# A change to a kernel

A Trainium2 kernel in raw Bass. Each change is traced through the code before it is run; then its result is given, and at the end why.

## The inputs

From the reference program:

~~~python
D_MODEL = 1024
BATCH = 1
SEQ = 256
DEPTH = 1
N_MEM = 256
EPS = 1e-5
NEG = -1e30
BIG = 1e30
N_HEADS_A = 8
N_KV_A = 2
HG_A = N_HEADS_A // N_KV_A
DH_A = 64
CMP_BLOCK = 32
CMP_STRIDE = 16
SUB_PER_CMP = CMP_BLOCK // CMP_STRIDE
SLC_BLOCK = 64
SUB_PER_SLC = SLC_BLOCK // CMP_STRIDE
N_SEL = 16
WINDOW = 512
PHI_HIDDEN = 128
Q_BLOCK = 64
N_HEADS_B = 4
DH_B = 128
CONV_K = 4
CHUNK = 64
NSA_Q = N_HEADS_A * DH_A
NSA_KV = N_KV_A * DH_A
NSA_GATES = 3 * N_HEADS_A
M_INNER = N_HEADS_B * DH_B
IN_COLS = NSA_Q + 6 * NSA_KV + NSA_GATES + 2 * M_INNER + 2 * N_HEADS_B + 2 * D_MODEL
N_HEADS_X = 4
DH_X = D_MODEL // N_HEADS_X
N_EXPERTS = 32
TOP_K = 4
D_FF = D_MODEL
SWIGLU_LIMIT = 7.0
SWIGLU_ALPHA = 1.702
MOE_BLOCK = 256
kernel_name = 'hybrid_nsa_mlstm_moe_block'
~~~

The reference program's inputs, by name, type and shape:

~~~text
x: float32 [1, 256, 1024]
mem: float32 [1, 256, 1024]
g_mix: float32 [1, 1024]
w_in: float32 [1, 1024, 4384]
pe_cmp_k: float32 [1, 32, 64]
pe_cmp_v: float32 [1, 32, 64]
w_phi1_k: float32 [1, 2048, 128]
w_phi2_k: float32 [1, 128, 64]
w_phi1_v: float32 [1, 2048, 128]
w_phi2_v: float32 [1, 128, 64]
w_conv: float32 [1, 4, 512]
b_conv: float32 [1, 512]
w_q_m: float32 [1, 4, 128, 128]
w_k_m: float32 [1, 4, 128, 128]
w_v_m: float32 [1, 4, 128, 128]
b_i: float32 [1, 4]
b_f: float32 [1, 4]
mh_gain: float32 [1, 512]
skip_m: float32 [1, 512]
w_up_a: float32 [1, 512, 1024]
w_up_b: float32 [1, 512, 1024]
w_o_mix: float32 [1, 1024, 1024]
g_x: float32 [1, 1024]
g_mem: float32 [1, 1024]
w_q_x: float32 [1, 1024, 1024]
w_k_x: float32 [1, 1024, 1024]
w_v_x: float32 [1, 1024, 1024]
w_o_x: float32 [1, 1024, 1024]
g_ffn: float32 [1, 1024]
w_router: float32 [1, 1024, 32]
b_router: float32 [1, 32]
w_gu: float32 [1, 32, 1024, 2048]
b_gu: float32 [1, 32, 2048]
w_down: float32 [1, 32, 1024, 1024]
b_down: float32 [1, 32, 1024]
g_final: float32 [1024]
~~~

## The kernel

This version passes the check below. Parts that the changes do not touch are left out, as marked.

~~~python
from contextlib import ExitStack
import concourse.bass as bass
from concourse import mybir
F32 = mybir.dt.float32
I32 = mybir.dt.int32
ALU = mybir.AluOpType
ACT = mybir.ActivationFunctionType
AX = mybir.AxisListType
P = 128
T = 256
TT = T // P
D = 1024
C = D // P
EPS = 1e-5
NEG = -1e30
HA, DA = 8, 64
PAIRS = HA // 2
CMP_BLOCK, CMP_STRIDE = 32, 16
NCMP = T // CMP_STRIDE - 1
CW = 16
HM, DM = 4, 128
HX = 4
NE, TOPK = 32, 4
SLOTS = 64
MORE = T // SLOTS - 1
NBLK = NE + T * TOPK // SLOTS - 1
BCOL = 48
# ... lines 28 to 34 left out
GW = XM0 - KW0
GCOL = GW + 2 * HM
R_MIX, R_X, R_MEM, R_FFN, R_BC, R_WC, R_GAIN, R_SKIP, R_PEK, R_PEV = 0, 8, 16, 24, 32, 36, 52, 56, 64, 96
SLOT_N = 6
# ... lines 39 to 45 stand in the diff
DMAS = {"kwg": 2, "phik": 2, "phiv": 2}
EXPERT_PIECES = ["gu0", "gu1", "gu2", "gu3", "dn0", "dn1"]
HEADS = 5
FILL = [("ga", n) for n in range(4)] + [("gb", n) for n in range(4)] + \
       [("kx", n) for n in range(4)] + [("vx", n) for n in range(4)]
# ... lines 51 to 57 stand in the diff
            g += [f"ta{h - 1}", f"tb{h - 1}"]
        if h < HA:
            g += [f"sc{h}_0", f"sc{h}_1"] + filler_names(h)[:1]
# ... lines 61 to 76 left out
    for h in range(1, HX):
        g += [f"pt{h}", f"ox{h - 1}"]
    g += [f"ox{HX - 1}"]
# ... lines 80 to 86 stand in the diff
        at[name] = (b, uses[b])
        uses[b] += 1
    return at
AT = placed_groups()
YB = 0
GBK, UBK, XBK, ZBK = 4, 5, 6, 7
def program(nc, A, out):
    ctx = ExitStack()
    with ctx:
        def sb(name, shape, dt=F32):
            return ctx.enter_context(nc.sbuf_tensor(name, shape, dt))
        def sem(name):
            return ctx.enter_context(nc.semaphore(name))
        ps = ctx.enter_context(nc.psum_tensor("ps", [P, BANKS, 512], F32))
        ring = sb("ring", [P, SLOT_N, SLOT_W])
        r_x = sb("r_x", [P, TT * D])
        r_odd = [sb(f"r_odd{j}", [P, SLOT_W]) for j in range(4)]
        r_gbx = sb("r_gbx", [P, 1672 + SLOT_W])
        r_odd.append(r_gbx[:, 1672:1672 + SLOT_W])
        r_at, r_mem = r_odd[0][:, 0:TT * D], r_odd[0][:, TT * D:SLOT_W]
        r_tp, r_hT = r_odd[1][:, 0:2 * HM * T], r_odd[1][:, 2 * HM * T:SLOT_W]
# ... lines 108 to 111 left out
        r_gb = r_gbx[:, 0:C * T]
# ... lines 113 to 117 left out
        r_p = r_tp[:, HM * T:2 * HM * T]
        r_dm = sb("r_dm", [P, 2 * 2 * T])
        kskw = r_at[:, 0:4 * T].rearrange("p (b g t) -> p b g t", b=2, g=2)
        vsvw = r_at[:, 4 * T:6 * T].rearrange("p (b t e) -> p b t e", b=2, t=TT)
        kcvc = r_at[:, 6 * T:8 * T].rearrange("p (b t) -> p b t", b=2)
# ... lines 123 to 138 left out
        def small(n):
            small_at[0] += n
            assert small_at[0] <= 512
            return sm[:, small_at[0] - n:small_at[0]]
        ss, msq, std, rstd = small(8), small(8), small(8), small(8)
# ... lines 144 to 157 left out
        hst = small(8)
        brow = small(NE)
        cst2 = small(16)
        lnm = small(8)
# ... lines 162 to 167 stand in the diff
        mem_tok = r_mem.rearrange("p (t d) -> p t d", t=TT)
        vx = mem_tok
        xs = r_xs.rearrange("p (t d) -> p t d", t=TT)
        mqk = r_xs.rearrange("p (h k t) -> p h k t", h=HM, k=2)
        hT = r_hT.rearrange("p (c t) -> p c t", c=C)
# ... lines 173 to 186 left out
        gmix = kcvc[0:C, 0, 0:P]
        so = r_so.rearrange("p (t d) -> p t d", t=TT)
        xm = r_xm.rearrange("p (h t) -> p h t", h=HM)
# ... lines 190 to 192 left out
        hs = r_tmp.rearrange("p (t h e) -> p t h e", t=TT, h=HM)
        blocks = r_dm[:, 0:2 * CMP_BLOCK * NCMP].rearrange("p (k s j) -> p k s j", k=2, s=CMP_BLOCK)
# ... lines 195 to 200 stand in the diff
        junk = {"mix": r_hT, "mem": r_memT, "x": r_xs, "ffn": r_xs}
        lg = r_gb[:, 0:64].rearrange("p (t e) -> p t e", t=TT)
        lgm = r_gb[:, 64:128].rearrange("p (t e) -> p t e", t=TT)
        top = r_gb[:, 128:144].rearrange("p (t e) -> p t e", t=TT)
        mask = r_gb[:, 144:208].rearrange("p (t e) -> p t e", t=TT)
        gexp = r_gb[:, 208:272].rearrange("p (t e) -> p t e", t=TT)
        gate = r_gb[:, 272:336].rearrange("p (t e) -> p t e", t=TT)
        gsum = r_gb[:, 336:340]
# ... lines 209 to 211 left out
        cnt = r_gb[0:NE, 864:865]
# ... lines 213 to 215 left out
        rank = r_gb[0:NE, 928:928 + MORE]
# ... lines 217 to 224 left out
        lge = r_gb[:, 1608:1672].rearrange("p (t e) -> p t e", t=TT)
        pos_b = r_kx[:, 1536:1536 + TT * BCOL].rearrange("p (t b) -> p t b", t=TT)
        gate_b = r_kx[:, 1536 + TT * BCOL:1536 + 2 * TT * BCOL].rearrange("p (t b) -> p t b", t=TT)
# ... lines 228 to 231 left out
        gfin = r_xmc[:, 0:D]
        odd_slot = [r_odd[j].rearrange("p (k n) -> p k n", k=2 if j < 4 else 4) for j in range(HEADS)]
# ... lines 234 to 242 left out
        placeg = r_dm[:, 256:512].rearrange("p (t s) -> p t s", t=TT)
        scat = r_dm[:, 512:768]
        loaded = [sem(f"loaded{i}") for i in range(SLOT_N)]
        freed = [sem(f"freed{i}") for i in range(SLOT_N)]
# ... lines 247 to 253 stand in the diff
        odd_freed = [sem(f"odd_freed{j}") for j in range(HEADS)]
        consts, p_chain = sem("consts"), sem("p_chain")
        v_chain, a_chain = sem("v_chain"), sem("a_chain")
        sq_done, msq_ready = sem("sq_done"), sem("msq_ready")
        std_ready, xs_ready = sem("std_ready"), sem("xs_ready")
        gate_e, blk_ready, gelu_in = sem("gate_e"), sem("blk_ready"), sem("gelu_in")
        gelu_e, gelu_done = sem("gelu_e"), sem("gelu_done")
        fabs_ready, softp_ready = sem("fabs_ready"), sem("softp_ready")
        rows_ready, em_done = sem("rows_ready"), sem("em_done")
        conv_ready, silu_e, xc_ready = sem("conv_ready"), sem("silu_e"), sem("xc_ready")
        cm_in, cm_e, cm_done = sem("cm_in"), sem("cm_e"), sem("cm_done")
        s_max, s_exp = sem("s_max"), sem("s_exp")
        s_fac, s_prob = sem("s_fac"), sem("s_prob")
# ... lines 267 to 273 stand in the diff
        g_limited, sig_done, h_ready = sem("g_limited"), sem("sig_done"), sem("h_ready")
# ... lines 275 to 282 stand in the diff
        for n, name in enumerate(PIECES):
            s = n % SLOT_N
            dmas[s] += DMAS.get(name, 1)
            slot_of[name], need[name] = s, 16 * dmas[s]
        eslot = {name: (len(PIECES) + j) % SLOT_N for j, name in enumerate(EXPERT_PIECES)}
        def bank(name):
            return ps[:, AT[name][0], :]
        def drained_of(eng, name):
            b, turn = AT[name]
            eng.wait_ge(drained[b], turn + 1)
        def filled_of(eng, name):
            b, turn = AT[name]
            eng.wait_ge(filled[b], turn + 1)
        def is_block(i, n):
            return isinstance(i, int) and i == n
        def wslot(name, rows_, width):
            return ring[:, slot_of[name], 0:rows_ * width].rearrange("p (c n) -> p c n", c=rows_)
# ... lines 300 to 302 left out
        gu_dram = A["w_gu"].rearrange("l e (j p k) n -> (l e) j p k n", k=2, p=P)
        dn_dram = A["w_down"].rearrange("l e (j p k) n -> (l e) j p k n", k=4, p=P)
        more = slice(NE, NE + 16)
# ... lines 306 to 315 stand in the diff
                if n >= SLOT_N:
                    filled_of(sp, LAST_USE[PIECES[n - SLOT_N]])
                w8 = wslot(name, C, 512)
# ... lines 319 to 327 left out
                elif name in ("phik", "phiv"):
                    w = wslot(name, CMP_BLOCK, P)
                    src = A["w_phi1_" + name[-1]][0].rearrange("(s d) n -> d s n", d=DA)
# ... lines 331 to 383 left out
            def odd_half(e, j, k):
                sp.dma_start(odd_slot[j][:, k], gu_dram[e, j][:, k]).then_inc(odd_loaded[j], 16)
            def odd_piece(e, j):
                sp.dma_start(odd_slot[j], gu_dram[e, j] if j < 4 else dn_dram[e, j - 4]).then_inc(odd_loaded[j], 16)
            def odd_heads(p):
                for j in range(HEADS):
                    sp.wait_ge(odd_freed[j], p)
                    odd_piece(p * 2 + 1, j)
            def even_heads(p):
                for j in range(HEADS):
                    sp.wait_ge(freed[eslot[EXPERT_PIECES[j]]], p)
                    expert_piece(p * 2, j)
            def others(i):
                for j in range(HEADS, 6):
                    sp.wait_ge(freed[eslot[EXPERT_PIECES[j]]], i)
                    expert_piece(i, j)
# ... lines 400 to 407 left out
            odd_piece(1, 4)
            filled_of(sp, "ox3")
# ... lines 410 to 416 stand in the diff
            even_heads(1)
            others(1)
            for p in (1, 2):
# ... lines 420 to 422 left out
                others(p * 2 + 1)
            with sp.Fori(3, NE // 2 - 1) as p:
                others(p * 2)
# ... lines 426 to 434 stand in the diff
            drained_of(sp, "meta")
            nblk = sp.value_load(cnt_i[0:1, 0:1], min_val=NE, max_val=NBLK)
            with sp.If(nblk > NE):
                with sp.Fori(NE, nblk) as i:
                    e = sp.value_load(cnt_i[0:1, bass.ds(i - (NE - 1), 1)], min_val=0, max_val=NE - 1)
                    for j in range(6):
# ... lines 441 to 449 stand in the diff
            def link(ins):
                count[0] += 1
                ins.then_inc(p_chain, 1)
                pool.wait_ge(p_chain, count[0])
# ... lines 454 to 462 left out
            link(pool.affine_select(out=ident[:], in_=ident[:], compare_op=ALU.not_equal, fill=1.0, base=0,
                                    pattern=[[-1, P]], channel_multiplier=1))
            pool.affine_select(out=causal[:, P:T], in_=causal[:, P:T], compare_op=ALU.is_ge, fill=NEG, base=0,
# ... lines 466 to 471 stand in the diff
                last = pool.affine_select(out=mmaskc[:, t], in_=ones[:, 0:CW], compare_op=ALU.is_ge, fill=0.0,
                                          base=P * t - (CMP_BLOCK - 1), pattern=[[-CMP_STRIDE, CW]],
                                          channel_multiplier=1)
# ... lines 475 to 482 left out
            for q in range(4):
                link(pool.affine_select(out=blksel4[:, 0:NE], in_=blksel4[:, 0:NE], compare_op=ALU.not_equal, fill=1.0,
                                        base=-q * NE, pattern=[[-1, NE]], channel_multiplier=1))
            pool.affine_select(out=strict, in_=ones[:], compare_op=ALU.is_gt, fill=0.0, base=0,
                               pattern=[[1, T]], channel_multiplier=-1).then_inc(consts, 1)
        @block.scalar
        def _(act):
            count = [0]
            def link(ins):
                count[0] += 1
                ins.then_inc(a_chain, 1)
                act.wait_ge(a_chain, count[0])
            def squares(n, name, src, prefix=None):
                for t in range(TT):
                    if prefix:
                        drained_of(act, f"{prefix}0_{t}")
                        drained_of(act, f"{prefix}1_{t}")
                    nc.scalar.activation(junk[name][:, t * D:(t + 1) * D], src[:, t], ACT.Square,
                                         accum_out=ss[:, 2 * n + t:2 * n + t + 1]).then_inc(sq_done, 1)
                act.wait_ge(msq_ready, n + 1)
                nc.scalar.activation(std[:, 2 * n:2 * n + 2], msq[:, 2 * n:2 * n + 2], ACT.Sqrt).then_inc(std_ready, 1)
            def gained(name, dst, g0, n):
                filled_of(act, name)
                b, _ = AT[name]
                for j in range(2):
                    last = nc.scalar.activation(dst[:, 2 * n + j], bank(name)[:, j * T:(j + 1) * T], ACT.Copy,
                                                scale=vT[:, g0 + 2 * n + j:g0 + 2 * n + j + 1])
                last.then_inc(drained[b], 1)
            def copy(name, dst, src, func=ACT.Copy, **kw):
                filled_of(act, name)
# ... lines 513 to 522 stand in the diff
            act.wait_ge(mem_loaded, 32)
            squares(1, "mem", mem_tok)
            copy("q0", qT[:, 0:2], bank("q0").rearrange("p (c t) -> p c t", c=2))
# ... lines 526 to 528 left out
            for half in range(2):
                for g in range(2):
                    nc.scalar.activation(kskw[half * DA:(half + 1) * DA, 1, g], bank("kwvw")[g * DA:(g + 1) * DA, 0:T],
# ... lines 532 to 541 stand in the diff
            act.wait_ge(conv_ready, 1)
            nc.scalar.activation(r_xc, r_tmp, ACT.Tanh, scale=0.5).then_inc(silu_e, 1)
            drained_of(act, "vec")
# ... lines 545 to 548 left out
            nc.scalar.activation(hid2, hid2, ACT.Tanh, scale=0.7978845608028654).then_inc(gelu_e, 1)
# ... lines 550 to 553 left out
            nc.scalar.activation(emcol, cmcol[:, 1], ACT.Exp, scale=-1.0).then_inc(em_done, 1)
# ... lines 555 to 623 left out
            def cross_scale(h):
                act.wait_ge(cx_inv, h + 1)
                for t in range(TT):
                    j = 2 * (h % 2) + t
                    last = nc.scalar.activation(px[h // 2][:, j], px[h // 2][:, j], ACT.Copy,
                                                scale=rinvx[:, 2 * h + t:2 * h + t + 1])
# ... lines 630 to 641 left out
            act.dma_start(wr, A["w_router"][0].rearrange("(c p) e -> p c e", p=P)).then_inc(wr_loaded, 16)
# ... lines 643 to 648 left out
            square_root_table()
            squares(3, "ffn", x_tok, "ro")
            act.wait_ge(r_top, 1)
# ... lines 652 to 680 stand in the diff
            def begin(name):
                b, turn = AT[name]
                if turn:
                    pe.wait_ge(drained[b], turn)
                return ps[:, b, :]
            def end(name, ins):
                ins.then_inc(filled[AT[name][0]], 1)
            def weights(name):
                pe.wait_ge(loaded[slot_of[name]], need[name])
# ... lines 690 to 696 left out
            def feature_group(name, ws, src, kk=C, ready=None):
                o = begin(name)
                for j, w in enumerate(ws):
                    for k in range(kk):
                        if ready and j == 0:
                            ready(k)
                        last = mm(o[:, j * T:(j + 1) * T], w(k), src[:, k, :], start=(k == 0), stop=(k == kk - 1))
                return last
            def token_part(o, w, n, src, t, ready=None):
                for k in range(C):
                    if ready:
                        ready(k)
                    last = mm(o, src[:, k, t * P:(t + 1) * P], w[:, k, 0:n], start=(k == 0), stop=(k == C - 1))
                return last
            def stationary(w, j):
                return lambda k: w[:, k, j * P:(j + 1) * P]
            def chunks_of(prefix):
                return lambda k: drained_of(pe, f"{prefix}{k // 2}")
            pe.wait_ge(consts, 1)
            pe.wait_ge(gmix_loaded, 16)
            end("gmix", nc.tensor.transpose(begin("gmix")[:, 0:C], gmix, ident[0:C, 0:C]))
            pe.wait_ge(xs_ready, 2)
# ... lines 719 to 726 left out
            end("vec", nc.tensor.transpose(begin("vec")[:, 0:P], vrow, ident[:]))
# ... lines 728 to 734 left out
            weights("kwg")
            w = wslot("kwg", C, GCOL)
            feature_group("kwvw", [stationary(w, 0)], hT)
# ... lines 738 to 757 stand in the diff
            oo = [begin("cmpA"), begin("cmpB")]
            wk, wv = wslot("phik", CMP_BLOCK, P), wslot("phiv", CMP_BLOCK, P)
# ... lines 760 to 767 left out
            pe.wait_ge(xs_ready, 4)
# ... lines 769 to 774 left out
            drained_of(pe, "cmpB")
# ... lines 776 to 995 left out
                cross_turn(h)
                cross_values(h - 1)
# ... lines 998 to 1006 stand in the diff
                    b = YB + 2 * t + n
# ... lines 1008 to 1014 stand in the diff
            mm(o[:, NE:2 * NE], strict[:, P:T], mask[:, 0], start=True, stop=False)
            end("slot", mm(o[:, NE:2 * NE], strict[:, 0:P], mask[:, 1], start=False, stop=True))
# ... lines 1017 to 1028 left out
            def scatter():
                for t in range(TT):
                    for n in range(2):
# ... lines 1032 to 1038 stand in the diff
                              skip_group_check=True)
                return last
            def slots_by_expert():
                o = begin("pos")
                mm(o[0:NE, 0:T], mask[:, 0], strict, start=True, stop=False)
                mm(o[0:NE, P:T], mask[:, 1], strict[:, 0:P], start=False, stop=True)
                for t in range(TT):
# ... lines 1046 to 1051 stand in the diff
                        mm(o[q * NE:(q + 1) * NE, t * P:(t + 1) * P], gate[:, t], ident[:], start=True, stop=True)
                for t in range(TT):
                    last = mm(o[0:NE, T:T + 1], mask[:, t], ones[:, 0:1], start=(t == 0), stop=(t == 1))
# ... lines 1055 to 1072 left out
            def down_biases():
                drained_of(pe, "cnt")
                for half in range(2):
                    if half:
                        pe.wait_ge(half_biased, 4)
                    for t in range(TT):
                        for n in range(2):
# ... lines 1080 to 1085 stand in the diff
                    return lambda k, a: odd_slot[j][:, k, a:a + 512]
                s = eslot[EXPERT_PIECES[j]]
                pe.wait_ge(loaded[s], uses * 16 + (16 * dmas[s] + 16))
                w = ring[:, s].rearrange("p (k n) -> p k n", k=2 if j < 4 else 4)
                return lambda k, a: w[:, k, a:a + 512]
            def biases():
                for b in range(2):
                    for n in range(2):
                        q = 2 * b + n
                        mm(ps[n * SLOTS:(n + 1) * SLOTS, GBK + b, :], cur[q * NE:(q + 1) * NE, :],
# ... lines 1096 to 1103 stand in the diff
                    last.then_inc(odd_freed[j] if odd and j < HEADS else freed[eslot[EXPERT_PIECES[j]]], 1)
                    after(j)
            def turn_places():
# ... lines 1107 to 1109 left out
            def turn_hidden():
                for c in range(4):
                    last = nc.tensor.transpose(ps[:, ZBK, c * P:(c + 1) * P], hact_rows[:, c], ident[:])
                last.then_inc(ht_done, 1)
            def down(i, heads_used, odd):
# ... lines 1115 to 1120 stand in the diff
            def tables(j):
                if j == 0:
                    slots_by_expert()
# ... lines 1124 to 1128 left out
                else:
                    down_biases()
# ... lines 1131 to 1137 stand in the diff
                        tables if with_tables else lambda j: None)
                if not is_block(i, 0):
                    pe.wait_ge(yslot_ready, i)
# ... lines 1141 to 1145 left out
                if not (is_block(i, NE - 2) or is_block(i, NE - 1)):
                    pe.wait_ge(place_ready, pair + 2)
                    pe.wait_ge(xg_ready, i + 2)
# ... lines 1149 to 1157 left out
            def late_block(i):
# ... lines 1159 to 1162 left out
                pe.wait_ge(xg_ready, i + 1)
# ... lines 1164 to 1180 left out
            drained_of(pe, "rt")
            drained_of(pe, "slot")
# ... lines 1183 to 1193 left out
            pe.wait_ge(yslot_ready, NE)
            pe.wait_ge(scat_ready, NE)
            scatter()
            nblk = pe.value_load(cnt_i[0:1, 0:1], min_val=NE, max_val=NBLK)
# ... lines 1198 to 1201 left out
        def _(dve):
            count = [0]
            V = nc.vector
            def link(ins):
                count[0] += 1
                ins.then_inc(v_chain, 1)
                dve.wait_ge(v_chain, count[0])
# ... lines 1209 to 1215 stand in the diff
                link(V.reciprocal(rstd[:, 2 * n:2 * n + 2], std[:, 2 * n:2 * n + 2]))
                for t in range(TT if dst is not None else 0):
                    V.tensor_scalar(dst[:, t], src[:, t], rstd[:, 2 * n + t:2 * n + t + 1], None, ALU.mult)\
                        .then_inc(xs_ready, 1)
            def gained(name, dst, g0, n):
                filled_of(dve, name)
                g = vT[:, g0 + 2 * n:g0 + 2 * n + 2].unsqueeze(2).broadcast_to([P, 2, T])
                drain(name, V.tensor_tensor(dst[:, 2 * n:2 * n + 2],
                                            bank(name).rearrange("p (c t) -> p c t", c=2), g, ALU.mult))
# ... lines 1225 to 1233 stand in the diff
            dve.wait_ge(mem_loaded, 32)
            norm(1, mem_tok, mem_tok)
            filled_of(dve, "vec")
            drain("vec", V.tensor_copy(vT[:, C:P], bank("vec")[:, C:P]))
            drained_of(dve, "vec")
# ... lines 1239 to 1241 left out
                    V.tensor_copy(kskw[half * DA:(half + 1) * DA, 0, g], bank("ksvs")[g * DA:(g + 1) * DA, 0:T])
            drain("ksvs", V.tensor_copy(vsvw[:, 0], bank("ksvs")[:, T:2 * T].rearrange("p (t e) -> p t e", t=TT)))
            drained_of(dve, "kcvc")
# ... lines 1245 to 1254 left out
            drain("gn", V.tensor_copy(gflat, bank("gn")[:, 0:2 * 24]))
# ... lines 1256 to 1258 left out
            drain("if", V.tensor_copy(rows[:, 1], bank("if")[32:32 + HM, T:2 * T]))
# ... lines 1260 to 1264 left out
            drain("xm1", V.tensor_copy(xm[:, 2:4], bank("xm1").rearrange("p (c t) -> p c t", c=2)))
# ... lines 1266 to 1473 left out
            def cross_inv(h):
                drained_of(dve, f"sx{h}")
                V.reciprocal(rinvx[:, 2 * h:2 * h + 2], rsumx[:, 2 * h:2 * h + 2]).then_inc(cx_inv, 1)
            def cross_turned(h):
                filled_of(dve, f"pt{h}")
                drain(f"pt{h}", V.tensor_copy(pxT[:, h % 2], bank(f"pt{h}").rearrange("p (m t) -> p m t", m=2)))
# ... lines 1480 to 1488 left out
            for h in range(1, HX):
                if h >= 2:
                    filled_of(dve, f"ox{h - 2}")
# ... lines 1492 to 1497 stand in the diff
                last = V.scalar_tensor_tensor(out=lg[:, t], in0=bank("rt")[:, t * NE:(t + 1) * NE],
                                              scalar=rstd[:, 6 + t:7 + t], in1=brow, op0=ALU.mult, op1=ALU.add)
            drain("rt", last)
            drained_of(dve, "rt")
# ... lines 1502 to 1504 left out
            V.tensor_scalar(negtop.unsqueeze(2), top[:, :, 0:1], -1.0, None, ALU.mult).then_inc(r_top, 1)
# ... lines 1506 to 1513 left out
            link(V.tensor_scalar(gsum[:, 0:2], gsum[:, 0:2], -1.0, float(TOPK), ALU.mult, ALU.add))
            for t in range(TT):
# ... lines 1516 to 1530 stand in the diff
                                        scalar=1024.0, in1=mask, op0=ALU.add, op1=ALU.mult))
            drain("slot", V.tensor_scalar(own, own, -1024.0, None, ALU.add))
            drained_of(dve, "slot")
            def pick_expert(i):
                V.tensor_copy(cur, blksel4[:, bass.ds(i, 1)].broadcast_to([P, SLOTS])).then_inc(cur_ready, 1)
# ... lines 1536 to 1542 left out
            def take_half(n, bank_, buf, q):
                dve.wait_ge(gathered, n + 1)
                V.tensor_tensor(xg[:, buf, 4 * q:4 * q + 4], ps[:, bank_, :].rearrange("p (c s) -> p c s", c=4),
                                gain_half[q], ALU.mult).then_inc(xg_ready, 1)
            def take_late(i):
                dve.wait_ge(gathered, i + 1)
                V.tensor_tensor(xg[:, 0, :, 0:SLOTS], ps[:, XBK, :].rearrange("p (c s) -> p c s", c=C), gain_ffn,
                                ALU.mult).then_inc(xg_ready, 1)
            def further_blocks():
                filled_of(dve, "pos")
                link(V.tensor_copy(mT, bank("pos")[0:NE, T:2 * T]))
                link(V.scalar_tensor_tensor(out=posT, in0=bank("pos")[0:NE, 0:T], scalar=1024.0, in1=mT, op0=ALU.add,
                                            op1=ALU.mult))
                drain("pos", V.tensor_scalar(posT, posT, -1024.0, None, ALU.add))
                filled_of(dve, "cnt")
                V.tensor_copy(gateT4, bank("cnt")[:, 0:T])
                drain("cnt", V.tensor_copy(cnt, bank("cnt")[0:NE, T:T + 1]))
                drained_of(dve, "cnt")
# ... lines 1561 to 1567 left out
                drain("rank", V.tensor_copy(rank, bank("rank")[0:NE, 0:MORE]))
# ... lines 1569 to 1582 left out
                link(V.tensor_copy(metas[:, 1:17], bank("meta")[0:1, 0:16]))
                link(V.tensor_reduce(metas[:, 0:1], bank("meta")[0:1, 16:16 + MORE], AX.X, ALU.add))
                link(V.tensor_scalar(metas[:, 0:1], metas[:, 0:1], float(NE), None, ALU.add))
                drain("meta", V.tensor_copy(cnt_i[:, 0:17], metas[:, 0:17]))
                filled_of(dve, "blk")
                V.tensor_copy(pos_b[:, :, more], bank("blk")[:, 0:32].rearrange("p (t b) -> p t b", t=TT))
                drain("blk", V.tensor_copy(gate_b[:, :, more], bank("blk")[:, 32:64].rearrange("p (t b) -> p t b", t=TT)))
# ... lines 1590 to 1605 left out
            def hidden_turned(i):
                dve.wait_ge(ht_done, i + 1)
                V.tensor_copy(hactT.rearrange("p c n s -> p (c n s)"), ps[:, ZBK, :]).then_inc(hT_ready, 1)
            def block_steps(i, pair, buf, odd, with_tables=False):
                if not is_block(i, 0):
                    dve.wait_ge(scat_ready, i)
                places_with_gates(i)
                if not odd and not is_block(i, NE - 2):
                    find_slots(i + 2, 2)
                if with_tables:
                    further_blocks()
                hidden(i, pair, odd)
                if not is_block(i, NE - 1):
                    pick_expert(i + 1)
                if not (is_block(i, NE - 2) or is_block(i, NE - 1)):
                    take_half(i + 2, XBK, 1 - buf, odd)
                hidden_turned(i)
# ... lines 1623 to 1630 left out
            def four_blocks(n, tables_in=None):
                for e in range(4):
# ... lines 1633 to 1638 stand in the diff
            four_blocks(0)
            with dve.Fori(1, 6) as n:
# ... lines 1641 to 1661 stand in the diff
        "w_gu", "b_gu", "w_down", "b_down", "g_final"]
def kernel(**inputs):
# ... lines 1664 to 1677 left out
~~~

## The check

Each version is built for the chip and then run in the instruction-level simulator with its race detector on. The run must end, and the outputs must be finite and agree with the reference within bounds. A version can fail by a data race, a semaphore race, a deadlock, NaN or inf, wrong values, a read of memory that it has not written, or a refusal by the build. The simulator fills memory that was never written with NaN and refuses most reads of bytes that still belong to an earlier tile.

## Change 1, to the kernel above

~~~diff
--- before.py
+++ after.py
@@ -39,7 +39,7 @@
 SLOT_W = 4096
 PIECES = ["q", "kcvs", "kwg", "xm", "phik", "phiv", "op", "ga0", "ga1", "gb0", "gb1",
           "kx0", "kx1", "vx0", "vx1", "ua", "ub", "om0", "om1", "qx0", "qx1", "ox0", "ox1"]
-LAST_USE = {"q": "q1", "kcvs": "ksvs", "kwg": "if", "xm": "xm1", "phik": "cmpB", "phiv": "cmpB", "op": "op1",
+LAST_USE = {"q": "q1", "kcvs": "ksvs", "kwg": "nw", "xm": "xm1", "phik": "cmpB", "phiv": "cmpB", "op": "op1",
             "ga0": "ga1", "ga1": "ga3", "gb0": "gb1", "gb1": "gb3", "kx0": "kx1", "kx1": "kx3", "vx0": "vx1",
             "vx1": "vx3", "ua": "ub3", "ub": "ub3", "om0": "om0_1", "om1": "om1_1", "qx0": "qx1", "qx1": "qx3",
             "ox0": "ro0_1", "ox1": "ro1_1"}
@@ -51,7 +51,7 @@
 def filler_names(step):
     return [f"{k}{n}" for k, n in FILL[2 * step:2 * step + 2]]
 def group_order():
-    g = ["gmix", "tm0", "tm1", "tm2", "tm3", "q0", "q1", "vec", "kcvc", "ksvs", "kwvw", "gn", "if", "xm0", "xm1",
+    g = ["gmix", "tm0", "tm1", "tm2", "tm3", "q0", "q1", "vec", "kcvc", "ksvs", "kwvw", "nw", "xm0", "gn", "if", "xm1",
          "cmpA", "cmpB", "te0", "te1", "te2", "te3", "op0", "cmpT", "op1", "cmp2", "csA", "csB", "mt"]
     for h in range(HA + 1):
         if h >= 1:
@@ -80,7 +80,7 @@
     g += ["ro0_0", "ro0_1", "ro1_0", "tf0", "tf1", "ro1_1", "tf2", "tf3"]
     return g
 BANKS = 8
-ROUTING = [("rt", 4), ("slot", 5), ("pos", 7), ("cnt", 6), ("rank", 7), ("meta", 6), ("blk", 7)]
+ROUTING = [("rw", 4), ("rt", 5), ("slot", 4), ("pos", 7), ("cnt", 6), ("rank", 7), ("meta", 6), ("blk", 7)]
 def placed_groups():
     at, uses = {}, [0] * BANKS
     for name, b in [(name, i % BANKS) for i, name in enumerate(group_order())] + ROUTING:
@@ -162,6 +162,8 @@
         warm = small(1)
         nmaxx, rsumx, rinvx, rs16 = small(8), small(8), small(8), small(2)
         iota_p = small(2)
+        eps_col = small(1)
+        stack4 = small(32)
         gain2 = small(C)
         x_tok = r_x[:].rearrange("p (t d) -> p t d", t=TT)
         pT = r_x[:].rearrange("p (b k n) -> p b k n", b=2, k=2)
@@ -195,6 +197,8 @@
         dm = r_dm[:].rearrange("p (b s t) -> p b s t", b=2, s=2)
         px = [r_p.rearrange("p (t m) -> p t m", t=4), r_tmp.rearrange("p (t m) -> p t m", t=4)]
         wr = r_kx[:, 1536:1536 + C * NE].rearrange("p (c e) -> p c e", c=C)
+        nar4 = r_p[:, 512:768]
+        rw4 = r_dm[:, 512:768]
         hid_rows, hidT, hid2 = r_p[:, 0:P], r_p[:, P:2 * P], r_p[:, 2 * P:3 * P]
         gelT = r_p[:, 3 * P:4 * P].rearrange("p (g k j) -> p g k j", g=2, k=2)
         pxT = r_dm[:].rearrange("p (b m t) -> p b m t", b=2, m=2)
@@ -247,7 +251,8 @@
         filled = [sem(f"filled{i}") for i in range(BANKS)]
         drained = [sem(f"drained{i}") for i in range(BANKS)]
         vrow_clear, vec_loaded, gmix_loaded = sem("vrow_clear"), sem("vec_loaded"), sem("gmix_loaded")
-        x_loaded, mem_loaded = sem("x_loaded"), sem("mem_loaded")
+        x_loaded, mem_loaded = [sem(f"x_loaded{t}") for t in range(TT)], sem("mem_loaded")
+        first_sq, first_scaled = sem("first_sq"), sem("first_scaled")
         small_loaded, wm_loaded, x_again, wr_loaded = sem("small_loaded"), sem("wm_loaded"), sem("x_again"), sem("wr_loaded")
         late_loaded, gfin_loaded = sem("late_loaded"), sem("gfin_loaded")
         odd_loaded = [sem(f"odd_loaded{j}") for j in range(HEADS)]
@@ -267,7 +272,7 @@
         dm_e, var_ready, lstd_ready = sem("dm_e"), sem("var_ready"), sem("lstd_ready")
         hn_ready, merged_ready = sem("hn_ready"), sem("merged_ready")
         cx_max, cx_inv, cx_prob = sem("cx_max"), sem("cx_inv"), sem("cx_prob")
-        r_top, r_exp, r_gate = sem("r_top"), sem("r_exp"), sem("r_gate")
+        r_top, r_exp, r_gate, r_mask = sem("r_top"), sem("r_exp"), sem("r_gate"), sem("r_mask")
         r_ovf, r_sel = sem("r_ovf"), sem("r_sel")
         place_ready, placeg_ready = sem("place_ready"), sem("placeg_ready")
         gathered, xg_ready = sem("gathered"), sem("xg_ready")
@@ -275,8 +280,9 @@
         cur_ready, ht_done, hT_ready, g_chain = sem("cur_ready"), sem("ht_done"), sem("hT_ready"), sem("g_chain")
         pt_done, scat_ready = sem("pt_done"), sem("scat_ready")
         half_biased = sem("half_biased")
-        yslot_ready, scattered = sem("yslot_ready"), sem("scattered")
-        fin_sq, fin_v, fin_std = sem("fin_sq"), sem("fin_v"), sem("fin_std")
+        yslot_ready, scattered = sem("yslot_ready"), [sem(f"scattered{t}") for t in range(TT)]
+        rest_loaded = [sem(f"rest_loaded{j}") for j in range(3)]
+        eps_ready, fin_std, fin_rstd = sem("eps_ready"), sem("fin_std"), sem("fin_rstd")
         out_ready, out_sem = sem("out_ready"), sem("out_sem")
         slot_of, need = {}, {}
         dmas = [0] * SLOT_N
@@ -306,10 +312,8 @@
         block = ctx.enter_context(nc.Block())
         @block.sync
         def _(sp):
-            sp.dma_start(gmix, A["g_mix"][0].rearrange("(c p) -> c p", p=P)).then_inc(gmix_loaded, 16)
             x_dram = A["x"][0].rearrange("(t p) d -> p t d", p=P)
-            for t in range(TT):
-                sp.dma_start(x_tok[:, t], x_dram[:, t]).then_inc(x_loaded, 16)
+            sp.dma_start(x_tok[:, 0], x_dram[:, 0]).then_inc(x_loaded[0], 16)
             def piece(name):
                 s = slot_of[name]
                 n = PIECES.index(name)
@@ -410,7 +414,7 @@
             odd_half(1, 0, 1)
             odd_half(1, 1, 0)
             first_block(range(4, 6))
-            sp.wait_ge(sq_done, 8)
+            sp.wait_ge(sq_done, 7)
             odd_half(1, 2, 1)
             filled_of(sp, "rt")
             odd_half(1, 1, 1)
@@ -426,9 +430,19 @@
                 odd_heads(p)
                 others(p * 2 + 1)
                 even_heads(p + 1)
+            def in_halves(dst, src, n, whole, rest):
+                sp.dma_start(dst[:, 0:n // 2], src[:, 0:n // 2]).then_inc(whole, 16)
+                sp.dma_start(dst[:, n // 2:n], src[:, n // 2:n]).then_inc(rest, 16)
             others(NE - 2)
-            odd_heads(NE // 2 - 1)
-            others(NE - 1)
+            for j in range(HEADS):
+                sp.wait_ge(odd_freed[j], NE // 2 - 1)
+                if j < 3:
+                    odd_piece(NE - 1, j)
+            in_halves(odd_slot[3], gu_dram[NE - 1, 3], 2, odd_loaded[3], rest_loaded[0])
+            in_halves(odd_slot[4], dn_dram[NE - 1, 0], 4, odd_loaded[4], rest_loaded[1])
+            s = eslot["dn1"]
+            sp.wait_ge(freed[s], NE - 1)
+            in_halves(ring[:, s].rearrange("p (k n) -> p k n", k=4), dn_dram[NE - 1, 1], 4, loaded[s], rest_loaded[2])
             sp.wait_ge(odd_freed[2], NE // 2)
             sp.dma_start(gfin, A["g_final"].rearrange("(a d) -> a d", a=1).partition_broadcast(P))\
                 .then_inc(gfin_loaded, 16)
@@ -441,9 +455,11 @@
                         sp.wait_ge(freed[eslot[EXPERT_PIECES[j]]], i - NE // 2 if j < HEADS else i)
                         expert_piece(e, j)
             for t in range(TT):
-                sp.wait_ge(out_ready, t + 1)
-                sp.dma_start(out[0, t * P:(t + 1) * P], x_tok[:, t]).then_inc(out_sem, 16)
-            sp.wait_ge(out_sem, 16 * TT)
+                for n in range(2):
+                    part = slice(n * 512, (n + 1) * 512)
+                    sp.wait_ge(out_ready, 2 * t + n + 1)
+                    sp.dma_start(out[0, t * P:(t + 1) * P, part], x_tok[:, t, part]).then_inc(out_sem, 16)
+            sp.wait_ge(out_sem, 16 * 2 * TT)
         @block.gpsimd
         def _(pool):
             count = [0]
@@ -466,6 +482,9 @@
                                pattern=[[-1, P]], channel_multiplier=1)
             pool.affine_select(out=upper, in_=ones[:, 0:P], compare_op=ALU.is_ge, fill=0.0, base=0,
                                pattern=[[1, P]], channel_multiplier=-1)
+            for q in range(4):
+                link(pool.affine_select(out=stack4, in_=stack4, compare_op=ALU.not_equal, fill=1.0, base=-32 * q,
+                                        pattern=[[-1, 32]], channel_multiplier=1))
             for t in range(TT):
                 pool.affine_select(out=rmaskc[:, t], in_=rmaskc[:, t], compare_op=ALU.is_ge, fill=NEG,
                                    base=P * t - (CMP_BLOCK - 1), pattern=[[-CMP_STRIDE, CW]], channel_multiplier=1)
@@ -513,10 +532,16 @@
                 nc.scalar.activation(dst, src, func, **kw).then_inc(drained[AT[name][0]], 1)
             def square_root_table():
                 nc.scalar.activation(warm, warm, ACT.Sqrt)
+            act.dma_start(gmix, A["g_mix"][0].rearrange("(c p) -> c p", p=P)).then_inc(gmix_loaded, 16)
+            act.dma_start(x_tok[:, 1], A["x"][0].rearrange("(t p) d -> p t d", p=P)[:, 1]).then_inc(x_loaded[1], 16)
             act.wait_ge(consts, 1)
             square_root_table()
-            act.wait_ge(x_loaded, 32)
-            squares(0, "mix", x_tok)
+            act.wait_ge(x_loaded[0], 16)
+            nc.scalar.activation(junk["mix"][:, 0:D], x_tok[:, 0], ACT.Square, accum_out=ss[:, 0:1]).then_inc(sq_done, 1)
+            act.wait_ge(msq_ready, 1)
+            nc.scalar.activation(std[:, 0:2], msq[:, 0:2], ACT.Sqrt).then_inc(std_ready, 1)
+            act.wait_ge(first_scaled, 1)
+            nc.scalar.activation(xs[:, 0], x_tok[:, 0], ACT.Copy, scale=rstd[:, 0:1]).then_inc(xs_ready, 1)
             drained_of(act, "gmix")
             gained("tm0", hT, R_MIX, 0)
             gained("tm2", hT, R_MIX, 2)
@@ -532,10 +557,11 @@
                                          ACT.Copy)
             nc.scalar.activation(vsvw[:, 1], bank("kwvw")[:, T:2 * T].rearrange("p (t e) -> p t e", t=TT), ACT.Copy)\
                 .then_inc(drained[AT["kwvw"][0]], 1)
+            copy("nw", nar4, bank("nw")[:, 0:T])
+            copy("xm0", xm[:, 0:2], bank("xm0").rearrange("p (c t) -> p c t", c=2))
             drained_of(act, "gn")
             nc.scalar.activation(gates[:].rearrange("p t h b -> p (t h b)"),
                                  gates[:].rearrange("p t h b -> p (t h b)"), ACT.Tanh, scale=0.5).then_inc(gate_e, 1)
-            copy("xm0", xm[:, 0:2], bank("xm0").rearrange("p (c t) -> p c t", c=2))
             act.wait_ge(fabs_ready, 1)
             link(nc.scalar.activation(rows[:, 3], rows[:, 2], ACT.Exp, scale=-1.0))
             nc.scalar.activation(rows[:, 3], rows[:, 3], ACT.Ln, bias=1.0).then_inc(softp_ready, 1)
@@ -652,29 +678,33 @@
             for t in range(TT):
                 last = nc.scalar.activation(gexp[:, t], lg[:, t], ACT.Exp, bias=negtop[:, t:t + 1])
             last.then_inc(r_exp, 1)
-            def block_steps(i):
+            def block_steps(i, last=False):
                 act.wait_ge(g_limited, i + 1)
                 nc.scalar.activation(sig, gact, ACT.Sigmoid, scale=1.702).then_inc(sig_done, 1)
                 act.wait_ge(pt_done, i + 1)
                 nc.scalar.activation(scat, ps[:, GBK, 0:T], ACT.Copy).then_inc(scat_ready, 1)
+                if last:
+                    square_root_table()
                 act.wait_ge(freed[eslot["dn1"]], i + 1)
                 nc.scalar.activation(y_slot, ps[:, ZBK, :], ACT.Copy).then_inc(yslot_ready, 1)
             block_steps(0)
-            with act.Fori(1, NE) as i:
+            with act.Fori(1, NE - 1) as i:
                 block_steps(i)
+            block_steps(NE - 1, True)
             drained_of(act, "meta")
             nblk = act.value_load(cnt_i[0:1, 0:1], min_val=NE, max_val=NBLK)
             with act.If(nblk > NE):
                 with act.Fori(NE, nblk) as i:
                     block_steps(i)
-            square_root_table()
-            act.wait_ge(scattered, nblk)
+                square_root_table()
+            act.wait_ge(eps_ready, 1)
             for t in range(TT):
-                nc.scalar.activation(r_hT[:, t * D:(t + 1) * D],
-                                     ps[:, YB + 2 * t:YB + 2 * t + 2, :].rearrange("p b n -> p (b n)"), ACT.Square,
-                                     accum_out=ss[:, t:t + 1]).then_inc(fin_sq, 1)
-            act.wait_ge(fin_v, 1)
-            nc.scalar.activation(std[:, 0:2], msq[:, 0:2], ACT.Sqrt).then_inc(fin_std, 1)
+                act.wait_ge(scattered[t], nblk)
+                link(nc.scalar.activation(r_hT[:, t * D:(t + 1) * D],
+                                          ps[:, YB + 2 * t:YB + 2 * t + 2, :].rearrange("p b n -> p (b n)"), ACT.Square,
+                                          accum_out=ss[:, t:t + 1]))
+                nc.scalar.activation(std[:, t:t + 1], ss[:, t:t + 1], ACT.Sqrt, scale=1.0 / D,
+                                     bias=eps_col).then_inc(fin_std, 1)
         @block.tensor
         def _(pe):
             mm = nc.tensor.matmul
@@ -738,20 +768,30 @@
             for t in range(TT):
                 last = token_part(bank("kwvw")[:, T + t * P:T + t * P + P], w[:, :, P:2 * P], P, hT, t)
             end("kwvw", last)
+            def narrow(name, cols_, src, ready=None):
+                o = begin(name)
+                for k in range(C):
+                    if ready:
+                        ready(k)
+                    j = 32 * (k % 4)
+                    last = mm(o[j:j + 32, 0:T], cols_(k), src[:, k, :], start=(k < 4), stop=(k >= 4),
+                              skip_group_check=True)
+                end(name, last)
+            narrow("nw", lambda k: w[:, k, 2 * P:2 * P + 32], hT)
+            weights("xm")
+            w = wslot("xm", C, 512)
+            end("xm0", feature_group("xm0", [stationary(w, 0), stationary(w, 1)], hT))
+            drained_of(pe, "nw")
             o = begin("gn")
             for t in range(TT):
-                last = token_part(o[:, t * 24:(t + 1) * 24], w[:, :, 2 * P:2 * P + 24], 24, hT, t)
+                last = mm(o[:, t * 24:(t + 1) * 24], nar4[:, t * P:(t + 1) * P], stack4[:, 0:24], start=True, stop=True)
             end("gn", last)
             o = begin("if")
-            for k in range(C):
-                for j in range(2):
-                    last = mm(o[32 * j:32 * j + HM, j * T:(j + 1) * T], w[:, k, GW + HM * j:GW + HM * j + HM], hT[:, k, :],
-                              start=(k == 0), stop=(k == C - 1))
+            for j in range(2):
+                last = mm(o[32 * j:32 * j + HM, j * T:(j + 1) * T], stack4[:, 24 + HM * j:24 + HM * j + HM], nar4,
+                          start=True, stop=True)
             end("if", last)
-            weights("xm")
-            w = wslot("xm", C, 512)
-            for n in range(2):
-                end(f"xm{n}", feature_group(f"xm{n}", [stationary(w, 2 * n), stationary(w, 2 * n + 1)], hT))
+            end("xm1", feature_group("xm1", [stationary(w, 2), stationary(w, 3)], hT))
             weights("phik")
             weights("phiv")
             pe.wait_ge(blk_ready, 2)
@@ -998,9 +1038,11 @@
             cross_values(HX - 1)
             project_and_turn("ro", "ox", oxT, "tf", chunks_of("ox"))
             pe.wait_ge(wr_loaded, 16)
+            narrow("rw", lambda k: wr[:, k, :], hT, chunks_of("tf"))
+            drained_of(pe, "rw")
             o = begin("rt")
             for t in range(TT):
-                last = token_part(o[:, t * NE:(t + 1) * NE], wr, NE, hT, t, chunks_of("tf"))
+                last = mm(o[:, t * NE:(t + 1) * NE], rw4[:, t * P:(t + 1) * P], stack4, start=True, stop=True)
             end("rt", last)
             for t in range(TT):
                 for n in range(2):
@@ -1008,7 +1050,7 @@
                     drained_of(pe, [name for name in AT if AT[name][0] == b][-1])
                     mm(ps[:, b, :], ident[:], x_tok[:, t, n * 512:(n + 1) * 512], start=True, stop=False,
                        skip_group_check=True)
-            pe.wait_ge(r_gate, 1)
+            pe.wait_ge(r_mask, 1)
             pe.wait_ge(consts, 2)
             o = begin("slot")
             mm(o[:, 0:NE], strict[:, 0:P], mask[:, 0], start=True, stop=True)
@@ -1032,7 +1074,7 @@
                         half = slice(n * SLOTS, (n + 1) * SLOTS)
                         last = mm(ps[:, YB + 2 * t + n, :], scat[half, t * P:(t + 1) * P], y_slot[half, :],
                                   start=False, stop=False, skip_group_check=True)
-                last.then_inc(scattered, 1)
+                    last.then_inc(scattered[t], 1)
             def halves(bk, stationary_, moving, start, stop):
                 for n in range(2):
                     last = mm(ps[n * SLOTS:(n + 1) * SLOTS, bk, :], stationary_, moving(n), start=start, stop=stop,
@@ -1046,6 +1088,7 @@
                     last = mm(o[0:NE, T + t * P:T + t * P + P], mask[:, t], ident[:], start=True, stop=True)
                 end("pos", last)
             def gates_and_counts():
+                pe.wait_ge(r_gate, 1)
                 o = begin("cnt")
                 for t in range(TT):
                     for q in range(4):
@@ -1080,6 +1123,9 @@
                             strip = slice((2 * n + half) * NE, (2 * n + half + 1) * NE)
                             mm(ps[:, YB + 2 * t + n, half * T:(half + 1) * T], gateT4[strip, t * P:(t + 1) * P],
                                bdn_rows[strip, :], start=False, stop=False, skip_group_check=True).then_inc(half_biased, 1)
+            def second_half(j, i):
+                if is_block(i, NE - 1) and j >= 3:
+                    pe.wait_ge(rest_loaded[j - 3], 16)
             def piece_rows(j, uses, odd):
                 if odd and j < HEADS:
                     pe.wait_ge(odd_loaded[j], uses * 16 + (32 if j < 3 else 16))
@@ -1096,8 +1142,12 @@
                            bgu_rows[q * NE:(q + 1) * NE, :], start=True, stop=False, skip_group_check=True)
             def gate_up(xs_, i, heads_used, odd, after):
                 for j in range(4):
+                    if is_block(i, 0) and j % 2 == 0:
+                        pe.wait_ge(xg_ready, 1 + j // 2)
                     w = piece_rows(j, heads_used if j < HEADS else i, odd)
                     for k in range(2):
+                        if k == 1:
+                            second_half(j, i)
                         kk = 2 * j + k
                         for b in range(2):
                             last = halves(GBK + b, xs_(kk), lambda n: w(k, b * D + n * 512), False, kk == 7)
@@ -1115,6 +1165,8 @@
                 for j in range(2):
                     w = piece_rows(4 + j, heads_used if 4 + j < HEADS else i, odd)
                     for k in range(4):
+                        if k == 2:
+                            second_half(4 + j, i)
                         last = halves(ZBK, hactT[:, k, j], lambda n: w(k, n * 512), j == 0 and k == 0,
                                       j == 1 and k == 3)
                     last.then_inc(odd_freed[4 + j] if odd and 4 + j < HEADS else freed[eslot[EXPERT_PIECES[4 + j]]], 1)
@@ -1131,7 +1183,8 @@
                     drained_of(pe, "blk")
                     drained_of(pe, "meta")
             def expert_block(i, pair, buf, odd, with_tables=False):
-                pe.wait_ge(xg_ready, pair * 2 + 2)
+                if not is_block(i, 0):
+                    pe.wait_ge(xg_ready, pair * 2 + 2)
                 if with_tables:
                     pe.wait_ge(yslot_ready, i)
                 gate_up(lambda kk: xg[:, buf, kk, odd * SLOTS:(odd + 1) * SLOTS], i, pair, odd,
@@ -1209,7 +1262,7 @@
             def drain(name, ins):
                 ins.then_inc(drained[AT[name][0]], 1)
             def norm(n, src, dst):
-                dve.wait_ge(sq_done, 2 * n + 2)
+                dve.wait_ge(sq_done, 2 * n + 1)
                 V.tensor_scalar(msq[:, 2 * n:2 * n + 2], ss[:, 2 * n:2 * n + 2], 1.0 / D, EPS, ALU.mult, ALU.add)\
                     .then_inc(msq_ready, 1)
                 dve.wait_ge(std_ready, n + 1)
@@ -1225,9 +1278,18 @@
             def col(r):
                 return vT[:, r:r + 1]
             dve.wait_ge(consts, 1)
+            dve.wait_ge(x_loaded[1], 16)
+            V.scalar_tensor_tensor(out=junk["mix"][:, D:2 * D], in0=x_tok[:, 1], scalar=1.0, in1=x_tok[:, 1],
+                                   op0=ALU.mult, op1=ALU.mult, accum_out=ss[:, 1:2]).then_inc(first_sq, 1)
             filled_of(dve, "gmix")
             drain("gmix", V.tensor_copy(vT[:, 0:C], bank("gmix")[:, 0:C]))
-            norm(0, x_tok, xs)
+            dve.wait_ge(sq_done, 1)
+            dve.wait_ge(first_sq, 1)
+            V.tensor_scalar(msq[:, 0:2], ss[:, 0:2], 1.0 / D, EPS, ALU.mult, ALU.add).then_inc(msq_ready, 1)
+            dve.wait_ge(std_ready, 1)
+            V.reciprocal(rstd[:, 0:2], std[:, 0:2]).then_inc(first_scaled, 1)
+            dve.wait_ge(first_scaled, 1)
+            V.tensor_scalar(xs[:, 1], x_tok[:, 1], rstd[:, 1:2], None, ALU.mult).then_inc(xs_ready, 1)
             drained_of(dve, "gmix")
             gained("tm1", hT, R_MIX, 1)
             gained("tm3", hT, R_MIX, 3)
@@ -1492,6 +1554,8 @@
                 cross_turned(h)
             residual_and_turned("ro", 1.0, "tf", R_FFN)
             norm(3, None, None)
+            filled_of(dve, "rw")
+            drain("rw", V.tensor_copy(rw4, bank("rw")[:, 0:T]))
             dve.wait_ge(consts, 2)
             filled_of(dve, "rt")
             for t in range(TT):
@@ -1516,15 +1580,8 @@
                 last = V.scalar_tensor_tensor(out=lge[:, t], in0=lgm[:, t], scalar=gsum[:, t:t + 1], in1=lge[:, t],
                                               op0=ALU.is_le, op1=ALU.mult)
             link(last)
-            link(V.tensor_tensor(mask, gate, lge, ALU.add))
-            dve.wait_ge(r_exp, 1)
-            link(V.tensor_tensor(gexp, gexp, mask, ALU.mult))
-            link(V.tensor_reduce(gsum[:, 0:2], gexp, AX.X, ALU.add))
-            link(V.reciprocal(gsum[:, 2:4], gsum[:, 0:2]))
-            V.tensor_tensor(gate, gexp, gsum[:, 2:4].unsqueeze(2).broadcast_to([P, TT, NE]), ALU.mult)\
-                .then_inc(r_gate, 1)
-            dve.wait_ge(r_gate, 1)
-            V.tensor_copy(gate_b[:, :, 0:NE], gate)
+            V.tensor_tensor(mask, gate, lge, ALU.add).then_inc(r_mask, 1)
+            dve.wait_ge(r_mask, 1)
             filled_of(dve, "slot")
             own = pos_b[:, :, 0:NE]
             link(V.scalar_tensor_tensor(out=own, in0=bank("slot")[:, 0:2 * NE].rearrange("p (t e) -> p t e", t=TT),
@@ -1633,6 +1690,14 @@
                     block_steps(n * 4 + e, n * 2 + e // 2, e // 2, e % 2, e == tables_in)
             find_slots(0, 2)
             pick_expert(0)
+            dve.wait_ge(r_exp, 1)
+            link(V.tensor_tensor(gexp, gexp, mask, ALU.mult))
+            link(V.tensor_reduce(gsum[:, 0:2], gexp, AX.X, ALU.add))
+            link(V.reciprocal(gsum[:, 2:4], gsum[:, 0:2]))
+            V.tensor_tensor(gate, gexp, gsum[:, 2:4].unsqueeze(2).broadcast_to([P, TT, NE]), ALU.mult)\
+                .then_inc(r_gate, 1)
+            dve.wait_ge(r_gate, 1)
+            link(V.tensor_copy(gate_b[:, :, 0:NE], gate))
             dve.wait_ge(late_loaded, 16 * 9)
             take_half(0, XBK, 0, 0)
             take_half(1, ZBK, 0, 1)
@@ -1641,21 +1706,21 @@
                 four_blocks(n)
             four_blocks(6, 0)
             four_blocks(7)
+            V.memset(eps_col, EPS).then_inc(eps_ready, 1)
             dve.wait_ge(scat_ready, NE)
             nblk = dve.value_load(cnt_i[0:1, 0:1], min_val=NE, max_val=NBLK)
             with dve.If(nblk > NE):
                 with dve.Fori(NE, nblk) as i:
                     late_steps(i)
-            dve.wait_ge(fin_sq, 2)
             dve.wait_ge(gfin_loaded, 16)
-            V.tensor_scalar(msq[:, 0:2], ss[:, 0:2], 1.0 / D, EPS, ALU.mult, ALU.add).then_inc(fin_v, 1)
-            dve.wait_ge(fin_std, 1)
-            V.reciprocal(rstd[:, 0:2], std[:, 0:2]).then_inc(fin_v, 1)
-            dve.wait_ge(fin_v, 2)
             for t in range(TT):
-                V.scalar_tensor_tensor(out=x_tok[:, t], in0=ps[:, YB + 2 * t:YB + 2 * t + 2, :]
-                                       .rearrange("p b n -> p (b n)"), scalar=rstd[:, t:t + 1], in1=gfin,
-                                       op0=ALU.mult, op1=ALU.mult).then_inc(out_ready, 1)
+                dve.wait_ge(fin_std, t + 1)
+                V.reciprocal(rstd[:, t:t + 1], std[:, t:t + 1]).then_inc(fin_rstd, 1)
+                dve.wait_ge(fin_rstd, t + 1)
+                for n in range(2):
+                    part = slice(n * 512, (n + 1) * 512)
+                    V.scalar_tensor_tensor(out=x_tok[:, t, part], in0=ps[:, YB + 2 * t + n, :], scalar=rstd[:, t:t + 1],
+                                           in1=gfin[:, part], op0=ALU.mult, op1=ALU.mult).then_inc(out_ready, 1)
 _INS = ["x", "mem", "g_mix", "w_in", "pe_cmp_k", "pe_cmp_v", "w_phi1_k", "w_phi2_k", "w_phi1_v", "w_phi2_v",
         "w_conv", "b_conv", "w_q_m", "w_k_m", "w_v_m", "b_i", "b_f", "mh_gain", "skip_m", "w_up_a", "w_up_b",
         "w_o_mix", "g_x", "g_mem", "w_q_x", "w_k_x", "w_v_x", "w_o_x", "g_ffn", "w_router", "b_router",
~~~

### Trace

1. The hunks, in order.
- LAST_USE: `kwg` now ends at "nw".
- group_order: "nw" is inserted, and xm0 moves before gn.
- ROUTING: "rw" on bank 4, rt on 5, slot on 4.
- `small`: `eps_col` (1) and `stack4` (32).
- Aliases: `nar4` = r_p 512:768, `rw4` = r_dm 512:768.
- Semaphores: x_loaded split, first_sq, first_scaled, r_mask, scattered split, rest_loaded, and new final ones.
- SP: loads only x half 0, threshold 8→7, last-expert pieces in halves, output in four parts.
- Pool: builds stack4.
- ACT: loads gmix and x half 1, squares only half 0, scales xs half 0, copies nw, reorders xm0, new tail.
- PE: `narrow`, gn/if/rt from partial sums, r_mask/r_gate waits, scattered[t], split waits in gate_up and down, block 0 waits.
- DVE: squares half 1, rw copy, gate computation moved, eps memset, new tail.

2. First norm. ACT waits `x_loaded[0]`, squares into r_hT 0:1024 and ss column 0, and raises sq_done to 1. DVE waits `x_loaded[1]`, writes r_hT 1024:2048 and ss column 1, first_sq=1. DVE waits for both, then writes msq. ACT waits msq_ready 1 and writes std. DVE's reciprocal raises first_scaled, and both engines wait on it before reading rstd.
Does `gained` collide with the junk? tm2 (ACT) writes hT 1024:1536 over DVE's junk, but ACT has passed msq_ready, which follows first_sq. tm1 (DVE) writes 512:1024 over ACT's junk, after sq_done 1. Both are ordered.

3. xs_ready gets one increment from each engine, and PE waits for 2, so both are needed. Can norm(1) add early? DVE reaches it after `gained("tm1", ...)`, which needs PE past xs_ready 2. The later wait for 4 is met by exactly 2+2.

4. sq_done totals are 1, 3, 5, 7. `norm` waits 2n+1 = 3, 5, 7 for n = 1, 2, 3, and SP waits 7, the full count. msq_ready and std_ready keep n+1.

5. The DVE square is `scalar_tensor_tensor(... op0=mult, op1=mult, accum_out=ss[:, 1:2])`. Is its accumulator a sum? The Trainium skill does not say for this instruction. A product would corrupt xs half 1. No printed line contradicts a sum, but none proves it either, so this stays a residual risk.

6. stack4. Pool tests p − 32q − j ≠ 0 and fills 1 where it fails, so row 32q+j has a 1 in column j. Each pass is linked. It reads stack4 first; the clearing of `sm` is in omitted lines. `warm`, also a `small`, is likewise read with no printed writer. stack4 is built before `mmaskc`; the exact first `consts` increment is omitted, so nothing is rested on it. `small` grows by 33 under a cap of 512; the full sum cannot be formed.

7. narrow "nw". For k=0..3, start=True writes partitions 0:32, 32:64, 64:96, 96:128; k=4..7 accumulates on the same quadrants. The skill's PSUM page clears bits per bank × quadrant, so k=1's start does not touch k=0's sum. Each output has M=32 and starts at a legal column tile. All 128 partitions of columns 0:256 are written before ACT copies them.
Columns 2P:2P+32 hold 24 gate columns and then 2·HM, given GCOL=GW+8 and the old GW offset following 24 gates. gn takes stack4 0:24, and if takes 24+4j: the same columns as before. The contraction over 128 rows adds the four partials. For gn, two start=True writes use disjoint columns and neither accumulates later, so cleared bits do no harm.

8. Banks: nw=3, xm0=4, gn=5, if=6, xm1=7, cmpA=0, cmpB=1. PE issues nw, xm0, gn, if, xm1. Is there a cycle? gn needs nw drained. ACT copies nw and xm0 before its `drained_of(act, "gn")`. xm0 is filled before PE waits on nw. DVE takes gn, if, xm1 in PE's order. Later groups still wait for the group eight places earlier: te3 waits on gn, op0 on if. All of those drain early. No cycle.

9. kwg's slot is reloaded after filled "nw". gn and if no longer read w, so this is correct. nar4 lies at r_p 512:768, clear of hid_rows, hidT, hid2 and gelT (0:512). The `px[0]` writes come in the cross section, long after.

10. Routing. narrow reads wr and hT with `chunks_of("tf")`. rw4 overlaps pxT[:, 1], which the ox3 matmuls read. DVE writes rw4 after filled rw, and matmuls complete in order, so those reads are over. scat uses the same bytes, but ACT writes it after pt_done 1, later on PE than rt. odd_half(1,1,1) overwrites r_hT only after filled rt, which follows rw. slot reuses bank 4 after rw is drained, and block biases follow the waits on rt and slot.

11. Gates. PE's slot needs only mask, signalled by r_mask. cnt needs gate and now waits r_gate. gate is overwritten after the r_mask wait. DVE waits r_exp before multiplying gexp, and `link(V.tensor_copy(gate_b...))` precedes the first `places_with_gates`. `find_slots(0, 2)` now runs before gate_b exists; its body is omitted. It feeds the gather, while a separate `places_with_gates` exists. PE reaches cnt only inside a block, after this code, so no deadlock.

12. Block 0. take_half q=0 fills chunks 0:4 and raises xg_ready to 1; q=1 fills 4:8 and raises it to 2. gate_up reads kk=2j+k: j=0,1 uses 0..3 after 1, j=2,3 uses 4..7 after 2. The second half still reads bank 7 meanwhile, but PE writes only banks 4 and 5 then.

13. Last expert. SP waits odd_freed[0..4] ≥ 15, then splits. PE needs odd_loaded[3] ≥ 15·16+16 = 256, reached by the sixteenth first-half. k=1 then waits rest_loaded[0]. down uses k=0,1 from the first half, and k=2 waits rest_loaded[1] or [2]. Each pair of DMAs in flight has separate semaphores, as the skill's DMA page advises. Is i an int on PE? The PE loop is omitted; `is_block(i, NE - 1)` already separates this block.

14. Tail. scattered[t] rises once per block after both n, all on PE. ACT may read banks 0,1 while PE writes 2,3: different banks, legal by the skill's collision rule. The accumulator is linked before Sqrt, and eps_col is guarded by eps_ready. fin_std t+1 orders DVE's reciprocal, and fin_rstd orders its read. DVE then reads banks 0,1 while ACT squares 2,3. The r_hT junk overwrites odd weights that PE has already used. Four out_ready steps match SP's waits 1..4, and out_sem reaches 64 = 16·2·2. With extra blocks, nblk sets the threshold and the Sqrt table is warmed again.

15. Weighing: no certain fault appears. The riskiest new access is rw4 over pxT and scat, closed by `filled_of(dve, "rw")` and pt_done. What remains is the accumulator meaning in step 5 and the omitted clearing of stack4. The forecast is a pass.

Verdict before the run: it passes the check (chance of passing: 82 in 100).

### Result

The version passed the check.

## Why change 1 passed

A near version failed with a data race:

~~~text
RaceCondition: Single-core race (core 0)
WRITE(r_gbx) without proper synchronization with prior op WRITE(r_gbx) that updates odd_loaded4 to 16, but this WRITE only waited on odd_loaded4 >= 0. The prior op is SDMA packets on HWDGE queue of SP (qSPDynamicHW) engines 0,1,2,3,4,5,6,7,8,9,10,11,12,13,14,15 (#55 on engine 0).
Prior Instruction I-133 :  SP DMACopy wait:S[filled5]>=16 out=[dt.float32@r_gbx_set+1672:[[5768, 128], [1, 4096]]] in=[dt.float32@in_w_down_dram_set+1048576:[[4096, 128], [1, 4096]]] queue=qSPDynamicHW mode=Copy oob_is_err=True cce_op=AluOpType.bypass single_packet=False ant_dge_precooked=True  update:S[odd_loaded4]+=16
[cut]
~~~

From that version to this one:

~~~diff
--- before.py
+++ after.py
@@ -199,5 +199,5 @@
         wr = r_kx[:, 1536:1536 + C * NE].rearrange("p (c e) -> p c e", c=C)
         nar4 = r_p[:, 512:768]
-        rw4 = r_gb[:, 1680:1936]
+        rw4 = r_dm[:, 512:768]
         hid_rows, hidT, hid2 = r_p[:, 0:P], r_p[:, P:2 * P], r_p[:, 2 * P:3 * P]
         gelT = r_p[:, 3 * P:4 * P].rearrange("p (g k j) -> p g k j", g=2, k=2)
~~~

`rw4` is a new 256-column scratch buffer, which DVE fills with `V.tensor_copy(rw4, bank("rw")[:, 0:T])`. Its placement is the fragile point. The line that keeps it right is `rw4 = r_dm[:, 512:768]`. No printed DMA targets that range. Its earlier use, `pxT[:, 1]`, is read by matmuls issued before "rw", and DVE waits `filled_of(dve, "rw")`. Its later use, `scat`, is written by ACT only after `pt_done`.

The near version used `r_gb[:, 1680:1936]`. `r_gb` starts at column 0 of `r_gbx`, but `r_odd.append(r_gbx[:, 1672:1672 + SLOT_W])` gives columns 1672 to 5767 to odd slot 4, so all 256 columns lay inside that slot. SP had already issued `odd_piece(1, 4)`. The message shows this DMA: `r_gbx_set+1672`, rows of 4096, `odd_loaded4` to 16. The second write is unnamed; it is likely the DVE copy, whose `filled` wait says nothing about that DMA.

The deciding rule comes from the message: a write over a DMA destination must be ordered after that DMA's completion, here by a wait that covers `odd_loaded4` at 16. The DMA page agrees that only the full count means landed. Adding only that wait would not have saved the near version: a copy after landing would overwrite expert weights (not run).

On a chip. No chip run of this version is shown, and a pass in the simulator leaves that open.

The trace in hindsight. The forecast was right. Step 10 decided it: it checked `rw4` against both `pxT[:, 1]` and `scat`, and step 15 rightly ranked it riskiest. It did not say outright that no printed DMA writes `r_dm`, which is the contrast with the near version. Step 5's doubt about the `accum_out` sum is settled for the simulator, as is step 6's about clearing `stack4`. Steps 6, 7, 11 and 13 leaned in part on left-out lines: the clearing of `sm`, the value of `GW`, the body of `find_slots`, and the PE loop that passes `i`. The pass supports them without showing those lines.

To carry over. When a change places a new scratch view in a shared buffer, compute its column range against every alias of the parent tensor, prefetch DMA slots included. A wait on the producer of the copied data does not by itself order the copy with a DMA into its destination.
